# A change to a kernel

A Trainium2 kernel in Tile. Each change is traced through the code before it is run; then its result is given, and at the end why.

## The inputs

From the reference program:

~~~python
D_MODEL = 1024
BATCH = 1
SEQ = 512
DEPTH = 2
DEC_BATCH = 8
DEC_SEQ = 1
PAST_LEN = 4096
PAGE_SIZE = 128
EXPAND = 2
D_A = D_MODEL
D_B = D_MODEL
D_AB = D_A + D_B
CONV_A_WIDTH = 31
CONV_B_WIDTH = 3
D_C = EXPAND * D_MODEL
N_C_HEADS = 8
C_HEAD_DIM = D_C // N_C_HEADS
CHUNK = 128
N_EVEN = (DEPTH + 1) // 2
N_ODD = DEPTH // 2
AB_SPLITS = (D_A, 2 * D_A, 2 * D_A + D_B, 2 * D_A + 2 * D_B, 2 * D_A + 3 * D_B)
AB_IN = 2 * D_A + 3 * D_B + D_AB
C_IN = 3 * D_C
DEEPNORM_ALPHA = (2 * DEPTH) ** 0.25
DEEPNORM_BETA = (8 * DEPTH) ** -0.25
LN_EPS = 1e-5
kernel_name = "hybrid_conformer_shortconv_chunkgmlp_decode_step"
_drawn_inputs = setup_inputs
def setup_inputs(seed: int = 0) -> dict:
    key = jax.random.key(seed)
    ks = jax.random.split(key, 20)
    f32 = jnp.float32
    nrm = lambda k, shape, s: jax.random.normal(k, shape, f32) * s
    return {
        "x_prompt": nrm(ks[0], (BATCH, SEQ, D_MODEL), 1.0),
        "x_sample": nrm(ks[1], (DEC_BATCH, DEC_SEQ, D_MODEL), 1.0),
        "cache_conv_a": nrm(ks[2], (N_EVEN, DEC_BATCH, CONV_A_WIDTH - 1, D_A), 0.5),
        "cache_conv_b": nrm(ks[3], (N_EVEN, DEC_BATCH, CONV_B_WIDTH - 1, D_B), 1.0),
        "w_in_ab": nrm(ks[4], (N_EVEN, D_MODEL, AB_IN), D_MODEL ** -0.5),
        "conv_a_w": nrm(ks[5], (N_EVEN, CONV_A_WIDTH, D_A), CONV_A_WIDTH ** -0.5),
        "conv_a_b": nrm(ks[6], (N_EVEN, D_A), 0.02),
        "norm_a_g": 1.0 + nrm(ks[7], (N_EVEN, D_A), 0.05),
        "norm_a_b": nrm(ks[8], (N_EVEN, D_A), 0.02),
        "conv_b_w": nrm(ks[9], (N_EVEN, CONV_B_WIDTH, D_B), CONV_B_WIDTH ** -0.5),
        "w_out_ab": nrm(ks[10], (N_EVEN, D_AB, D_MODEL), DEEPNORM_BETA * D_AB ** -0.5),
        "w_in_c": nrm(ks[11], (N_ODD, D_MODEL, C_IN), D_MODEL ** -0.5),
        "w_s_c": nrm(ks[12], (N_ODD, N_C_HEADS, CHUNK, CHUNK), CHUNK ** -0.5),
        "b_s_c": 1.0 + nrm(ks[13], (N_ODD, N_C_HEADS, CHUNK), 0.1),
        "norm_v_g": 1.0 + nrm(ks[14], (N_ODD, D_C), 0.05),
        "norm_v_b": nrm(ks[15], (N_ODD, D_C), 0.02),
        "w_out_c": nrm(ks[16], (N_ODD, D_C, D_MODEL), DEEPNORM_BETA * D_C ** -0.5),
        "ln_g": 1.0 + nrm(ks[17], (DEPTH, D_MODEL), 0.05),
        "ln_b": nrm(ks[18], (DEPTH, D_MODEL), 0.02),
    }
def setup_inputs(seed=0):
    import zlib
    import numpy as np
    out = dict(_drawn_inputs(seed))
    spreads = {}
    factors = {'conv_a_b': 8.0, 'norm_a_g': 8.0, 'norm_a_b': 31.193, 'b_s_c': 3.692, 'norm_v_b': 2.752}
    for name, (base, spread) in spreads.items():
        noise = np.random.default_rng([zlib.crc32(name.encode()), seed]).standard_normal(out[name].shape)
        drawn = base * np.exp(spread * noise) if base else spread * noise
        out[name] = __import__('jax').numpy.asarray(drawn.astype(out[name].dtype))
    for name, factor in factors.items():
        out[name] = (out[name] * factor).astype(out[name].dtype)
    return out
~~~

## The kernel

This version passes the check below.

~~~python
import math
from contextlib import ExitStack
import concourse.bass as bass
import concourse.tile as tile
from concourse import mybir
from concourse._compat import with_exitstack
from concourse.masks import make_identity
F32 = mybir.dt.float32
F32R = mybir.dt.float32r
AF = mybir.ActivationFunctionType
ALU = mybir.AluOpType
AX = mybir.AxisListType
P = 128
D = 1024
E2 = 2048
SEQ = 512
NS = 8
T = SEQ + NS
TH = T // 2
KT = 8
WA = 31
WB = 3
PADA = WA - 1
PADB = WB - 1
NH = 8
NC = 4
ALPHA = 4.0 ** 0.25
EPS = 1e-5
PA_W = 0
PA_B = 31
PA_G = 32
PA_BB = 33
PB_W = 34
LN0_G, LN0_B, LN1_G, LN1_B = 37, 38, 39, 40
NPA = 41
LEAD = 5
@with_exitstack
def decoder_kernel(
    ctx: ExitStack,
    tc: tile.TileContext,
    xT: bass.AP,
    wu: bass.AP,
    cache_a: bass.AP,
    cache_b: bass.AP,
    pa_in: bass.AP,
    pv_in: bass.AP,
    wsT_in: bass.AP,
    bs_in: bass.AP,
    ws00_in: bass.AP,
    y_out: bass.AP,
    cap_out: bass.AP,
    cas_out: bass.AP,
    cbp_out: bass.AP,
    cbs_out: bass.AP,
    vs_out: bass.AP,
):
    nc = tc.nc
    const = ctx.enter_context(tc.tile_pool(name="const", bufs=1))
    slots = ctx.enter_context(tc.tile_pool(name="slots", bufs=1))
    wpool = ctx.enter_context(tc.tile_pool(name="wpool", bufs=1))
    tpool = ctx.enter_context(tc.tile_pool(name="tpool", bufs=1))
    tiny = ctx.enter_context(tc.tile_pool(name="tiny", bufs=1))
    zps = ctx.enter_context(tc.tile_pool(name="zps", bufs=3, space=bass.MemoryType.PSUM))
    mps = ctx.enter_context(tc.tile_pool(name="mps", bufs=2, space=bass.MemoryType.PSUM))
    def xs_slot(dt, name):
        return slots.tile([P, T], dt, tag="X", name=name, bufs=16)
    def y_slot(dt, name, n=T):
        return slots.tile([P, n], dt, tag="Y", name=name, bufs=17)
    def ab_slot(name):
        return slots.tile([P, T], F32, tag="AB", name=name, bufs=16)
    def tmp(name):
        return tpool.tile([P, T], F32, tag="T", name=name, bufs=9)
    def zt(name):
        return zps.tile([P, 2, 512], F32, tag="z", name=name)
    def mt(name):
        return mps.tile([P, 512], F32, tag="m", name=name)
    def zh(z):
        return z[:, :, :TH]
    def two(t):
        return t.rearrange("p (a b) -> p a b", a=2)
    def hs(h):
        return slice(h * TH, (h + 1) * TH)
    xh, xl = [], []
    for k in range(KT):
        x = tmp(f"x_{k}")
        nc.sync.dma_start(x, xT[:, k, :])
        h = xs_slot(F32R, f"xh_{k}")
        nc.scalar.copy(h, x)
        lo = xs_slot(F32R, f"xl_{k}")
        nc.vector.tensor_tensor(lo, x, h.bitcast(F32), op=ALU.subtract)
        xh.append(h)
        xl.append(lo)
    n_units = wu.shape[0]
    units = []
    def load_unit(wtag=("W", 12)):
        n = len(units)
        raw = wpool.tile([P, KT, P], F32, tag="raw", name=f"raw_{n}", bufs=3)
        nc.sync.dma_start(raw, wu[n])
        hi = wpool.tile([P, KT, P], F32R, tag=wtag[0], name=f"whi_{n}", bufs=wtag[1])
        nc.scalar.copy(hi, raw)
        lo = wpool.tile([P, KT, P], F32R, tag=wtag[0], name=f"wlo_{n}", bufs=wtag[1])
        nc.vector.tensor_tensor(lo, raw, hi.bitcast(F32), op=ALU.subtract)
        units.append((hi, lo))
    EXTRA = set()
    for base in (64, 128):
        EXTRA.update((base + 6, base + 7))
    def unit(n):
        while len(units) < min(n + 1 + LEAD, n_units):
            load_unit(("M", 4) if len(units) in EXTRA else ("W", 12))
        return units[n]
    def mm(ps, w, ah, al, h):
        hi, lo = w
        for k in range(KT):
            for j, (a, b) in enumerate(((hi, ah), (lo, ah), (hi, al))):
                nc.tensor.matmul(
                    ps,
                    a[:, k, :],
                    b[k][:, hs(h)],
                    start=(k == 0 and j == 0),
                    stop=(k == KT - 1 and j == 2),
                )
    def mm2(z, w, ah, al):
        hi, lo = w
        for k in range(KT):
            for h in range(2):
                for j, (a, b) in enumerate(((hi, ah), (lo, ah), (hi, al))):
                    nc.tensor.matmul(
                        z[:, h, :TH],
                        a[:, k, :],
                        b[k][:, hs(h)],
                        start=(k == 0 and j == 0),
                        stop=(k == KT - 1 and j == 2),
                    )
    unit(0)
    pa = const.tile([P, KT, NPA], F32, name="pa")
    nc.gpsimd.dma_start(pa, pa_in)
    pv = const.tile([P, 2 * KT, 2], F32, name="pv")
    nc.gpsimd.dma_start(pv, pv_in)
    ws00 = const.tile([P, NH], F32, name="ws00")
    nc.gpsimd.dma_start(ws00, ws00_in)
    ones_d = const.tile([P, P], F32, name="ones_d")
    nc.gpsimd.memset(ones_d, 1.0 / D)
    ident = const.tile([P, P], F32, name="ident")
    make_identity(nc, ident)
    eps = const.tile([P, 1], F32, name="eps")
    nc.gpsimd.memset(eps, EPS)
    neg_half = const.tile([P, NS], F32, name="neg_half")
    nc.gpsimd.memset(neg_half, -0.5)
    xs = []
    for j in range(2):
        t = wpool.tile([P, 4, NS, WA], F32, tag="M", name=f"xs_{j}", bufs=4)
        nc.gpsimd.dma_start(t, cache_a[:, 4 * j : 4 * j + 4])
        xs.append(t)
    xb = tiny.tile([P, KT, NS, WB], F32, name="xb")
    nc.gpsimd.dma_start(xb, cache_b)
    cA, sB = [], []
    apads, chs = [], []
    BG = 100000
    def background():
        return tc.high_priority(-BG)
    def conv_pair(pair):
        with background():
            for i in pair:
                nc.scalar.activation(
                    cA[i][:, :SEQ],
                    apads[i][:, 0:SEQ],
                    AF.Identity,
                    scale=pa[:, i, PA_W : PA_W + 1],
                    bias=pa[:, i, PA_B : PA_B + 1],
                )
            for j in range(1, WA):
                for i in pair:
                    nc.vector.scalar_tensor_tensor(
                        cA[i][:, :SEQ],
                        apads[i][:, j : j + SEQ],
                        pa[:, i, PA_W + j : PA_W + j + 1],
                        cA[i][:, :SEQ],
                        op0=ALU.mult,
                        op1=ALU.add,
                    )
    n = 0
    for i in range(KT):
        z = zt(f"z_gate{i}")
        mm2(z, unit(n), xh, xl)
        n += 1
        sg = tmp(f"sg_{i}")
        nc.scalar.activation(two(sg), zh(z), AF.Sigmoid)
        z = zt(f"z_val{i}")
        mm2(z, unit(n), xh, xl)
        n += 1
        ap = y_slot(F32, f"apad_{i}", PADA + T)
        apads.append(ap)
        nc.gpsimd.memset(ap[:, :PADA], 0.0)
        nc.vector.tensor_tensor(two(ap[:, PADA:]), zh(z), two(sg), op=ALU.mult)
        nc.gpsimd.tensor_copy(xs[i // 4][:, i % 4, :, PADA], ap[:, PADA + SEQ :])
        nc.gpsimd.dma_start(cap_out[:, i, :], ap[:, SEQ : SEQ + PADA])
        cA.append(ab_slot(f"cA_{i}"))
        if i % 2 == 1:
            conv_pair((i - 1, i))
        z = zt(f"z_c{i}")
        mm2(z, unit(n), xh, xl)
        n += 1
        c = tmp(f"c_{i}")
        nc.scalar.copy(two(c), zh(z))
        z = zt(f"z_h{i}")
        mm2(z, unit(n), xh, xl)
        n += 1
        ch = y_slot(F32, f"ch_{i}", PADB + T)
        chs.append(ch)
        nc.gpsimd.memset(ch[:, :PADB], 0.0)
        nc.vector.tensor_tensor(two(ch[:, PADB:]), zh(z), two(c), op=ALU.mult)
        nc.gpsimd.tensor_copy(xb[:, i, :, PADB], ch[:, PADB + SEQ :])
        nc.gpsimd.dma_start(cbp_out[:, i, :], ch[:, SEQ : SEQ + PADB])
        s = ab_slot(f"sB_{i}")
        sB.append(s)
        nc.scalar.mul(s[:, :SEQ], ch[:, 0:SEQ], pa[:, i, PB_W : PB_W + 1])
        for j in range(1, WB):
            nc.vector.scalar_tensor_tensor(
                s[:, :SEQ],
                ch[:, j : j + SEQ],
                pa[:, i, PB_W + j : PB_W + j + 1],
                s[:, :SEQ],
                op0=ALU.mult,
                op1=ALU.add,
            )
    nc.gpsimd.dma_start(cbs_out, xb)
    prodb = tmp("prodb")[:, : KT * NS * WB].rearrange("p (a b c) -> p a b c", a=KT, b=NS)
    nc.vector.tensor_tensor(
        prodb,
        xb,
        pa[:, :, None, PB_W : PB_W + WB].to_broadcast([P, KT, NS, WB]),
        op=ALU.mult,
    )
    sbs = tiny.tile([P, KT, NS], F32, name="sbs")
    nc.vector.tensor_reduce(sbs, prodb, axis=AX.X, op=ALU.add)
    for i in range(KT):
        nc.gpsimd.tensor_copy(sB[i][:, SEQ:], sbs[:, i, :])
    with background():
        for j in range(2):
            nc.gpsimd.dma_start(cas_out[:, 4 * j : 4 * j + 4], xs[j])
            proda = wpool.tile([P, 4, NS, WA], F32, tag="M", name=f"proda_{j}", bufs=4)
            nc.vector.tensor_tensor(
                proda,
                xs[j],
                pa[:, 4 * j : 4 * j + 4, None, PA_W : PA_W + WA].to_broadcast([P, 4, NS, WA]),
                op=ALU.mult,
            )
            cas = tiny.tile([P, 4, NS], F32, name=f"cas_{j}")
            nc.vector.tensor_reduce(cas, proda, axis=AX.X, op=ALU.add)
            for i in range(4 * j, 4 * j + 4):
                nc.scalar.activation(
                    cA[i][:, SEQ:], cas[:, i - 4 * j, :], AF.Identity, bias=pa[:, i, PA_B : PA_B + 1]
                )
    def col_stats(dst, src, func, bias=0.0):
        for h in range(2):
            m = mt("st")
            nc.tensor.matmul(m[:, :TH], ones_d, src[:, hs(h)], start=True, stop=True)
            nc.scalar.activation(dst[:, hs(h)], m[:, :TH], func, bias=bias)
    with background():
        tot = tmp("tot_a")
        nc.vector.tensor_tensor(tot, cA[0], cA[1], op=ALU.add)
        for i in range(2, KT):
            nc.vector.tensor_tensor(tot, tot, cA[i], op=ALU.add)
        mean = tmp("mean_a")
        col_stats(mean, tot, AF.Copy)
        ssq = None
        for i in range(KT):
            nc.vector.tensor_tensor(cA[i], cA[i], mean, op=ALU.subtract)
            sq = tmp(f"sq_a{i}")
            nc.scalar.activation(sq, cA[i], AF.Square)
            if ssq is None:
                ssq = sq
            else:
                nc.vector.tensor_tensor(ssq, ssq, sq, op=ALU.add)
        rstd = tmp("rstd_a")
        col_stats(rstd, ssq, AF.Sqrt, bias=eps)
        nc.vector.reciprocal(rstd, rstd)
        for i in range(KT):
            nc.vector.tensor_tensor(cA[i], cA[i], rstd, op=ALU.mult)
            nc.scalar.activation(
                cA[i],
                cA[i],
                AF.Silu,
                scale=pa[:, i, PA_G : PA_G + 1],
                bias=pa[:, i, PA_BB : PA_BB + 1],
            )
    for i in range(KT):
        z = zt(f"z_post{i}")
        mm2(z, unit(n), xh, xl)
        n += 1
        nc.vector.tensor_tensor(two(sB[i]), zh(z), two(sB[i]), op=ALU.mult)
    def gated(br, tag):
        nonlocal n
        yh, yl = [], []
        for i in range(KT):
            z = zt(f"z_g{tag}{i}")
            mm2(z, unit(n), xh, xl)
            n += 1
            g = tmp(f"silu_{tag}{i}")
            nc.scalar.activation(two(g), zh(z), AF.Silu)
            nc.vector.tensor_tensor(g, g, br[i], op=ALU.mult)
            h = y_slot(F32R, f"yh_{tag}{i}")
            nc.scalar.copy(h, g)
            lo = y_slot(F32R, f"yl_{tag}{i}")
            nc.vector.tensor_tensor(lo, g, h.bitcast(F32), op=ALU.subtract)
            yh.append(h)
            yl.append(lo)
        return yh, yl
    yh, yl = gated(sB, "b")
    res = []
    for d in range(KT):
        xr = tmp(f"xr_{d}")
        nc.sync.dma_start(xr, xT[:, d, :])
        z = zt(f"z_o{d}")
        mm2(z, unit(n), yh, yl)
        n += 1
        r = ab_slot(f"r_{d}")
        nc.vector.scalar_tensor_tensor(two(r), two(xr), ALPHA, zh(z), op0=ALU.mult, op1=ALU.add)
        res.append(r)
    yh, yl = gated(cA, "a")
    def out_half(base, h, yh, yl, res, lnc, done):
        c = hs(h)
        tot = tpool.tile([P, TH], F32, tag="S", name=f"tot_{base}_{h}", bufs=4)
        for d in range(KT):
            z = zt(f"z_p{base}_{h}_{d}")
            mm(z[:, 0, :TH], unit(base + d), yh, yl, h)
            nc.vector.tensor_tensor(res[d][:, c], z[:, 0, :TH], res[d][:, c], op=ALU.add)
            if d == 1:
                nc.vector.tensor_tensor(tot, res[0][:, c], res[1][:, c], op=ALU.add)
            elif d > 1:
                nc.vector.tensor_tensor(tot, tot, res[d][:, c], op=ALU.add)
        def norm():
            m = mt(f"mean_{base}_{h}")
            nc.tensor.matmul(m[:, :TH], ones_d, tot, start=True, stop=True)
            ssq = None
            for d in range(KT):
                nc.vector.tensor_tensor(res[d][:, c], res[d][:, c], m[:, :TH], op=ALU.subtract)
                sq = tpool.tile([P, TH], F32, tag="S", name=f"sq_{base}_{h}_{d}", bufs=4)
                nc.scalar.activation(sq, res[d][:, c], AF.Square)
                if ssq is None:
                    ssq = sq
                else:
                    nc.vector.tensor_tensor(ssq, ssq, sq, op=ALU.add)
            m = mt(f"var_{base}_{h}")
            nc.tensor.matmul(m[:, :TH], ones_d, ssq, start=True, stop=True)
            rstd = tpool.tile([P, TH], F32, tag="S", name=f"rstd_{base}_{h}", bufs=4)
            nc.scalar.activation(rstd, m[:, :TH], AF.Sqrt, bias=eps)
            nc.vector.reciprocal(rstd, rstd)
            for d in range(KT):
                nc.vector.tensor_tensor(res[d][:, c], res[d][:, c], rstd, op=ALU.mult)
                nc.scalar.activation(
                    res[d][:, c],
                    res[d][:, c],
                    AF.Identity,
                    scale=pa[:, d, lnc : lnc + 1],
                    bias=pa[:, d, lnc + 1 : lnc + 2],
                )
                done(d, h)
        return norm
    x1h = [None] * KT
    x1l = [None] * KT
    def split_x1(d, h):
        c = hs(h)
        if h == 0:
            x1h[d] = xs_slot(F32R, f"x1h_{d}")
            x1l[d] = xs_slot(F32R, f"x1l_{d}")
        nc.scalar.copy(x1h[d][:, c], res[d][:, c])
        nc.vector.tensor_tensor(
            x1l[d][:, c], res[d][:, c], x1h[d][:, c].bitcast(F32), op=ALU.subtract
        )
    out_half(n, 0, yh, yl, res, LN0_G, split_x1)()
    out_half(n, 1, yh, yl, res, LN0_G, split_x1)()
    n += KT
    wt = wpool.tile([P, NH, P], F32, tag="M", name="wt", bufs=4)
    nc.gpsimd.dma_start(wt, wsT_in)
    bs = wpool.tile([P, NH, P], F32, tag="M", name="bs", bufs=4)
    nc.gpsimd.dma_start(bs, bs_in)
    nc.gpsimd.affine_select(
        wt, wt, pattern=[[0, NH], [1, P]], compare_op=ALU.is_ge, fill=0.0, base=0, channel_multiplier=-1
    )
    NV = 2 * KT
    NVF = 6
    vt = [None] * NV
    vtok = [None] * NV
    vs = tiny.tile([P, NV, NS], F32, name="vs")
    stats = tiny.tile([P, NC, NV, 6], F32, name="stats")
    def v_evac(i, ps, h):
        nc.scalar.activation(vt[i][:, hs(h)], ps, AF.Gelu_apprx_tanh)
    def v_tok(i):
        nc.gpsimd.tensor_copy(vs[:, i, :], vt[i][:, SEQ:])
        m = mt(f"vt_{i}")
        for c in range(NC):
            nc.tensor.transpose(m[:, c * P : (c + 1) * P], vt[i][:, c * P : (c + 1) * P], ident)
        t = ab_slot(f"vtok_{i}")
        nc.scalar.copy(t[:, :SEQ], m)
        for c in range(NC):
            nc.vector.bn_stats(stats[:, c, i, :], t[:, c * P : (c + 1) * P])
        vtok[i] = t
    for i in range(0, NVF, 2):
        z = zt(f"z_v{i}_0")
        for j in range(2):
            mm(z[:, j, :TH], unit(n + i + j), x1h, x1l, 0)
            vt[i + j] = y_slot(F32, f"v_{i + j}")
            v_evac(i + j, z[:, j, :TH], 0)
    for i in range(0, NVF, 2):
        z = zt(f"z_v{i}_1")
        for j in range(2):
            mm(z[:, j, :TH], unit(n + i + j), x1h, x1l, 1)
            v_evac(i + j, z[:, j, :TH], 1)
            if i + j > 0:
                v_tok(i + j - 1)
    for i in range(NVF, NV):
        z = zt(f"z_v{i}")
        mm2(z, unit(n + i), x1h, x1l)
        vt[i] = y_slot(F32, f"v_{i}")
        nc.scalar.activation(two(vt[i]), zh(z), AF.Gelu_apprx_tanh)
        v_tok(i - 1)
    n += NV
    mix = [None] * NV
    def u_units(g0):
        nonlocal n
        gu = []
        for i in range(g0, g0 + 4):
            z = zt(f"z_u{i}")
            mm2(z, unit(n), x1h, x1l)
            n += 1
            t = tmp(f"gu_{i}")
            nc.scalar.activation(two(t), zh(z), AF.Gelu_apprx_tanh)
            gu.append(t)
            if i == 0:
                v_finish()
        return gu
    mv = tiny.tile([P, NC, 2], F32, name="mv")
    rs = tiny.tile([P, NC], F32, name="rs")
    mixs = tiny.tile([P, NV, NS], F32, name="mixs")
    rowsum = wpool.tile([P, NH, P], F32, tag="M", name="rowsum", bufs=4)
    def v_finish():
        v_tok(NV - 1)
        for c in range(NC):
            nc.vector.bn_aggr(mv[:, c, :], stats[:, c, :, :].rearrange("p a b -> p (a b)"))
        nc.vector.tensor_scalar_add(rs, mv[:, :, 1], EPS)
        nc.gpsimd.tensor_tensor(rs, rs, neg_half[:, :NC], op=ALU.pow)
        for i in range(NV):
            for c in range(NC):
                nc.vector.tensor_scalar(
                    vtok[i][:, c * P : (c + 1) * P],
                    vtok[i][:, c * P : (c + 1) * P],
                    mv[:, c, 0:1],
                    rs[:, c : c + 1],
                    op0=ALU.subtract,
                    op1=ALU.mult,
                )
        for j in range(2):
            m = mt(f"rows_{j}")
            nc.tensor.matmul(
                m, ones_d, wt[:, 4 * j : 4 * j + 4, :].rearrange("p a b -> p (a b)"), start=True, stop=True
            )
            nc.scalar.mul(
                rowsum[:, 4 * j : 4 * j + 4, :].rearrange("p a b -> p (a b)"), m, float(D)
            )
        ssum = tiny.tile([P, NS], F32, name="ssum")
        nc.vector.tensor_reduce(ssum, vs.rearrange("p a b -> p b a"), axis=AX.X, op=ALU.add)
        m = mt("vs_mean")
        nc.tensor.matmul(m[:, :NS], ones_d, ssum, start=True, stop=True)
        smean = tiny.tile([P, NS], F32, name="smean")
        nc.vector.tensor_scalar_mul(smean, m[:, :NS], 0.5)
        bc = lambda t: t[:, None, :].to_broadcast([P, NV, NS])
        nc.vector.tensor_tensor(vs, vs, bc(smean), op=ALU.subtract)
        vq = tmp("vq")[:, : NV * NS].rearrange("p (a b) -> p a b", a=NV)
        nc.vector.tensor_tensor(vq, vs, vs, op=ALU.mult)
        qsum = tiny.tile([P, NS], F32, name="qsum")
        nc.vector.tensor_reduce(qsum, vq.rearrange("p a b -> p b a"), axis=AX.X, op=ALU.add)
        m = mt("vs_var")
        nc.tensor.matmul(m[:, :NS], ones_d, qsum, start=True, stop=True)
        srs = tiny.tile([P, NS], F32, name="srs")
        nc.vector.tensor_scalar(srs, m[:, :NS], 0.5, EPS, op0=ALU.mult, op1=ALU.add)
        nc.gpsimd.tensor_tensor(srs, srs, neg_half, op=ALU.pow)
        nc.vector.tensor_tensor(vs, vs, bc(srs), op=ALU.mult)
        pb = lambda j: pv[:, :, j : j + 1].to_broadcast([P, NV, NS])
        nc.vector.tensor_tensor(vs, vs, pb(0), op=ALU.mult)
        nc.vector.tensor_tensor(vs, vs, pb(1), op=ALU.add)
        nc.gpsimd.dma_start(vs_out, vs)
        four = lambda t: t.rearrange("p (a c) b -> p a c b", c=2)
        nc.vector.tensor_tensor(
            four(mixs), four(vs), ws00[:, :, None, None].to_broadcast([P, NH, 2, NS]), op=ALU.mult
        )
        nc.vector.tensor_tensor(
            four(mixs), four(mixs), bs[:, :, None, 0:1].to_broadcast([P, NH, 2, NS]), op=ALU.add
        )
    def mix_unit(i):
        h = i // 2
        cm = tpool.tile([P, P], F32, tag="cm", name=f"cm_{i}", bufs=2)
        nc.vector.scalar_tensor_tensor(
            cm, rowsum[:, h, :], pv[:, i, 1:2], bs[:, h, :], op0=ALU.mult, op1=ALU.add
        )
        m = mt(f"mix_{i}")
        for c in range(NC):
            nc.tensor.matmul(
                m[:, c * P : (c + 1) * P], vtok[i][:, c * P : (c + 1) * P], wt[:, h, :], start=True, stop=True
            )
        t = tmp(f"mix_{i}")
        nc.vector.scalar_tensor_tensor(
            t[:, :SEQ].rearrange("p (c t) -> p c t", c=NC),
            m.rearrange("p (c t) -> p c t", c=NC),
            pv[:, i, 0:1],
            cm[:, None, :].to_broadcast([P, NC, P]),
            op0=ALU.mult,
            op1=ALU.add,
        )
        nc.gpsimd.tensor_copy(t[:, SEQ:], mixs[:, i, :])
        mix[i] = t
    def c_group(g0):
        nonlocal n
        gu = u_units(g0)
        for i in range(g0, g0 + 4):
            mix_unit(i)
            nc.vector.tensor_tensor(mix[i], mix[i], gu[i - g0], op=ALU.mult)
        for i in range(g0, g0 + 4):
            z = zt(f"z_gc{i}")
            mm2(z, unit(n), x1h, x1l)
            n += 1
            g = tmp(f"silu_c{i}")
            nc.scalar.activation(two(g), zh(z), AF.Silu)
            nc.vector.tensor_tensor(g, g, mix[i], op=ALU.mult)
            h = y_slot(F32R, f"y1h_{i}")
            nc.scalar.copy(h, g)
            lo = y_slot(F32R, f"y1l_{i}")
            nc.vector.tensor_tensor(lo, g, h.bitcast(F32), op=ALU.subtract)
            yh.append(h)
            yl.append(lo)
    yh, yl = [], []
    c_group(0)
    c_group(4)
    res = []
    for d in range(KT):
        z = zt(f"z_q{d}")
        mm2(z, unit(n), yh, yl)
        n += 1
        r = ab_slot(f"r1_{d}")
        nc.vector.scalar_tensor_tensor(
            two(r), two(x1h[d].bitcast(F32)), ALPHA, zh(z), op0=ALU.mult, op1=ALU.add
        )
        nc.vector.scalar_tensor_tensor(
            r, x1l[d].bitcast(F32), ALPHA, r, op0=ALU.mult, op1=ALU.add
        )
        res.append(r)
    yh, yl = [], []
    c_group(8)
    c_group(12)
    def store(d, h):
        nc.sync.dma_start(y_out[:, d, hs(h)], res[d][:, hs(h)])
    out_half(n, 0, yh, yl, res, LN1_G, store)()
    out_half(n, 1, yh, yl, res, LN1_G, store)()
def _units(w, e0, e1):
    w = w[:, e0:e1]
    n = (e1 - e0) // P
    return w.reshape(KT, P, n, P).transpose(2, 1, 0, 3)
def _chan(a, n):
    a = a.reshape(a.shape[:-1] + (n, P))
    k = a.ndim
    return a.transpose((k - 1, k - 2) + tuple(range(k - 2)))
def kernel(**inputs):
    import numpy as np
    import concourse.bacc as bacc
    from concourse.bass_utils import run_bass_kernel_spmd
    a = {k: np.asarray(v) for k, v in inputs.items()}
    x = np.concatenate([a["x_prompt"][0], a["x_sample"][:, 0]], axis=0)
    xT = _chan(x, KT)
    wab, woab = a["w_in_ab"][0], a["w_out_ab"][0]
    wc, woc = a["w_in_c"][0], a["w_out_c"][0]
    val, gate = _units(wab, 0, D), _units(wab, D, 2 * D)
    post, pre = _units(wab, 2 * D, 3 * D), _units(wab, 3 * D, 4 * D)
    hh, ga, gb = _units(wab, 4 * D, 5 * D), _units(wab, 5 * D, 6 * D), _units(wab, 6 * D, 7 * D)
    first = np.stack([gate, val, pre, hh], axis=1).reshape(4 * KT, P, KT, P)
    u, v, g = _units(wc, 0, E2), _units(wc, E2, 2 * E2), _units(wc, 2 * E2, 3 * E2)
    parts = [first, post, gb, _units(woab[D:], 0, D), ga, _units(woab[:D], 0, D), v]
    for half in range(2):
        for q in range(2):
            s = slice(8 * half + 4 * q, 8 * half + 4 * q + 4)
            parts += [u[s], g[s]]
        parts.append(_units(woc[half * D : (half + 1) * D], 0, D))
    wu = np.concatenate(parts, axis=0)
    ca = _chan(a["cache_conv_a"][0], KT)
    ca = np.concatenate([ca, np.zeros(ca.shape[:3] + (1,), ca.dtype)], axis=3)
    cb = _chan(a["cache_conv_b"][0], KT)
    cb = np.concatenate([cb, np.zeros(cb.shape[:3] + (1,), cb.dtype)], axis=3)
    pa = np.concatenate(
        [
            a["conv_a_w"][0],
            a["conv_a_b"],
            a["norm_a_g"],
            a["norm_a_b"],
            a["conv_b_w"][0],
            a["ln_g"][0:1],
            a["ln_b"][0:1],
            a["ln_g"][1:2],
            a["ln_b"][1:2],
        ],
        axis=0,
    )
    pa = _chan(pa, KT)
    pv = _chan(np.concatenate([a["norm_v_g"], a["norm_v_b"]], axis=0), 2 * KT)
    wsT = a["w_s_c"][0].transpose(2, 0, 1)
    bs = np.broadcast_to(a["b_s_c"][0][None], (P, NH, P))
    ws00 = np.broadcast_to(a["w_s_c"][0][:, 0, 0][None], (P, NH))
    ins = {
        "xT": xT, "wu": wu, "cache_a": ca, "cache_b": cb, "pa": pa, "pv": pv,
        "wsT": wsT, "bs": bs, "ws00": ws00,
    }
    outs = {
        "y": (P, KT, T),
        "cap": (P, KT, PADA),
        "cas": (P, KT, NS, WA),
        "cbp": (P, KT, PADB),
        "cbs": (P, KT, NS, WB),
        "vs": (P, 2 * KT, NS),
    }
    nc = bacc.Bacc("TRN2", target_bir_lowering=False, num_devices=1)
    arrays, args = {}, []
    for name, arr in ins.items():
        arr = np.ascontiguousarray(arr)
        arrays[f"in_{name}"] = arr
        args.append(nc.dram_tensor(f"in_{name}", arr.shape, F32, kind="ExternalInput").ap())
    for name, shape in outs.items():
        args.append(nc.dram_tensor(f"out_{name}", shape, F32, kind="ExternalOutput").ap())
    with tile.TileContext(nc) as tc:
        decoder_kernel(tc, *args)
    r = run_bass_kernel_spmd(nc, [arrays], core_ids=[0]).results[0]
    y = r["out_y"].transpose(2, 1, 0).reshape(T, D)
    back = lambda t, w: t.transpose(2, 3, 1, 0).reshape(NS, w, D)
    return (
        y[None, :SEQ],
        y[SEQ:, None, :],
        r["out_cap"].transpose(2, 1, 0).reshape(1, 1, PADA, D),
        back(r["out_cas"], WA)[None, :, 1:],
        r["out_cbp"].transpose(2, 1, 0).reshape(1, 1, PADB, D),
        back(r["out_cbs"], WB)[None, :, 1:],
        r["out_vs"].transpose(2, 1, 0).reshape(1, NS, 1, E2),
    )
~~~

## The check

Each version is built for the chip and then run in the instruction-level simulator with its race detector on. The run must end, and the outputs must be finite and agree with the reference within bounds. A version can fail by a data race, a semaphore race, a deadlock, NaN or inf, wrong values, a read of memory that it has not written, or a refusal by the build. The simulator fills memory that was never written with NaN and refuses most reads of bytes that still belong to an earlier tile. Tile gives a tile its slot at its first write; tiles of one tag take their slots in the order in which the code first writes them, while other ready work may be reordered; a deadlock over slots is found when the kernel is built.

## Change 1, to the kernel above

~~~diff
--- before.py
+++ after.py
@@ -60,14 +60,15 @@
     wpool = ctx.enter_context(tc.tile_pool(name="wpool", bufs=1))
     tpool = ctx.enter_context(tc.tile_pool(name="tpool", bufs=1))
     tiny = ctx.enter_context(tc.tile_pool(name="tiny", bufs=1))
-    zps = ctx.enter_context(tc.tile_pool(name="zps", bufs=3, space=bass.MemoryType.PSUM))
+    cps = ctx.enter_context(tc.tile_pool(name="cps", bufs=2, space=bass.MemoryType.PSUM))
+    zps = ctx.enter_context(tc.tile_pool(name="zps", bufs=2, space=bass.MemoryType.PSUM))
     mps = ctx.enter_context(tc.tile_pool(name="mps", bufs=2, space=bass.MemoryType.PSUM))
     def xs_slot(dt, name):
         return slots.tile([P, T], dt, tag="X", name=name, bufs=16)
     def y_slot(dt, name, n=T):
         return slots.tile([P, n], dt, tag="Y", name=name, bufs=17)
     def ab_slot(name):
-        return slots.tile([P, T], F32, tag="AB", name=name, bufs=16)
+        return slots.tile([P, T], F32, tag="AB", name=name, bufs=8)
     def tmp(name):
         return tpool.tile([P, T], F32, tag="T", name=name, bufs=9)
     def zt(name):
@@ -99,8 +100,10 @@
         hi = wpool.tile([P, KT, P], F32R, tag=wtag[0], name=f"whi_{n}", bufs=wtag[1])
         nc.scalar.copy(hi, raw)
         lo = wpool.tile([P, KT, P], F32R, tag=wtag[0], name=f"wlo_{n}", bufs=wtag[1])
-        nc.vector.tensor_tensor(lo, raw, hi.bitcast(F32), op=ALU.subtract)
+        eng = nc.gpsimd if n in ON_POOL else nc.vector
+        eng.tensor_tensor(lo, raw, hi.bitcast(F32), op=ALU.subtract)
         units.append((hi, lo))
+    ON_POOL = {n for n in range(1, 56) if n % 2}
     EXTRA = set()
     for base in (64, 128):
         EXTRA.update((base + 6, base + 7))
@@ -160,24 +163,24 @@
         return tc.high_priority(-BG)
     def conv_pair(pair):
         with background():
+            acc = {}
             for i in pair:
-                nc.scalar.activation(
-                    cA[i][:, :SEQ],
-                    apads[i][:, 0:SEQ],
-                    AF.Identity,
-                    scale=pa[:, i, PA_W : PA_W + 1],
-                    bias=pa[:, i, PA_B : PA_B + 1],
-                )
+                acc[i] = cps.tile([P, SEQ], F32, tag="cv", name=f"acc_{i}")
+                nc.scalar.mul(acc[i], apads[i][:, 0:SEQ], pa[:, i, PA_W : PA_W + 1])
             for j in range(1, WA):
                 for i in pair:
                     nc.vector.scalar_tensor_tensor(
-                        cA[i][:, :SEQ],
+                        acc[i],
                         apads[i][:, j : j + SEQ],
                         pa[:, i, PA_W + j : PA_W + j + 1],
-                        cA[i][:, :SEQ],
+                        acc[i],
                         op0=ALU.mult,
                         op1=ALU.add,
                     )
+            for i in pair:
+                nc.scalar.activation(
+                    cA[i][:, :SEQ], acc[i], AF.Identity, bias=pa[:, i, PA_B : PA_B + 1]
+                )
     n = 0
     for i in range(KT):
         z = zt(f"z_gate{i}")
@@ -211,7 +214,7 @@
         nc.vector.tensor_tensor(two(ch[:, PADB:]), zh(z), two(c), op=ALU.mult)
         nc.gpsimd.tensor_copy(xb[:, i, :, PADB], ch[:, PADB + SEQ :])
         nc.gpsimd.dma_start(cbp_out[:, i, :], ch[:, SEQ : SEQ + PADB])
-        s = ab_slot(f"sB_{i}")
+        s = slots.tile([P, T], F32, tag="SB", name=f"sB_{i}", bufs=8)
         sB.append(s)
         nc.scalar.mul(s[:, :SEQ], ch[:, 0:SEQ], pa[:, i, PB_W : PB_W + 1])
         for j in range(1, WB):
@@ -623,7 +626,7 @@
         args.append(nc.dram_tensor(f"in_{name}", arr.shape, F32, kind="ExternalInput").ap())
     for name, shape in outs.items():
         args.append(nc.dram_tensor(f"out_{name}", shape, F32, kind="ExternalOutput").ap())
-    with tile.TileContext(nc) as tc:
+    with tile.TileContext(nc, schedule_with_timeline_sim=True) as tc:
         decoder_kernel(tc, *args)
     r = run_bass_kernel_spmd(nc, [arrays], core_ids=[0]).results[0]
     y = r["out_y"].transpose(2, 1, 0).reshape(T, D)
~~~

### Trace

1. Hunks in order.
- Pools: `cps` is new in PSUM with `bufs=2`, `zps` goes from 3 to 2, and `mps` stays at 2. Tag `AB` in `slots` goes from `bufs=16` to `bufs=8`.
- `load_unit`: the `lo` subtraction runs on `nc.gpsimd` for odd n in 1..55. `ON_POOL` is a new name.
- `conv_pair`: the accumulator moves from `cA[i][:, :SEQ]` to a PSUM tile, tag `cv`. The bias moves to a final activation.
- `sB_{i}` leaves tag `AB` for a new tag `SB` with `bufs=8`.
- `TileContext` gets `schedule_with_timeline_sim=True`.

2. PSUM space. `zt` is `[P, 2, 512]` F32, which is 4096 bytes or 2 banks. `mt` and `acc` are 2048 bytes, 1 bank each. Before the change: 3*2 + 2 = 8 banks. After it: 2*1 + 2*2 + 2*1 = 8 banks. It fits exactly.

3. SBUF space. A `[P, T]` F32 tile is 520*4 = 2080 bytes. Before, AB held 16*2080 = 33280. After, AB and SB hold 8*2080 + 8*2080 = 33280. Nothing else in SBUF changes size, so the total equals that of the passing kernel. The limit is not moved.

4. `ON_POOL`. Is it bound before use? `ON_POOL = {...}` is executed after `def load_unit` and before `unit(0)`, the first call. The closure resolves. The pool operands are `lo`, `raw`, `hi`, all SBUF tiles in `wpool`; no PSUM operand reaches GpSimd. The arithmetic is an fp32 subtraction into F32R, of the same shapes as on VectorE. It closes.

5. Convolution accumulator. The first write of `acc[i]` is `nc.scalar.mul(acc[i], apads[i][:, 0:SEQ], ...)` over all 512 columns. Each later step reads `acc[i]` (PSUM) and `apads` (SBUF) with a `[P, 1]` SBUF scalar. The Trainium skill's PSUM page allows a VectorE instruction one PSUM tensor input and asks for 4-byte writes; both hold here. For pair (0, 1): tap 0 comes from ScalarE, taps 1 to 30 from VectorE, then `cA[i][:, :SEQ]` = acc + bias. The sum is the same up to fp32 order of addition. Each acc tile has its own bank, so no other engine's tile shares it.

6. Slots of `cv`. Pair (2, 3) needs `acc_0` and `acc_1` released, and the last reader of each is the pair's Identity activation. That activation writes `cA_0` or `cA_1`, the first tiles of AB, whose slots are free. The last pair (6, 7) fills `cA_6` and `cA_7`, AB tiles 7 and 8. With `bufs=8` all eight fit. No cycle arises here.

7. Slots of `SB`. `sB_0..7` take eight slots and no later tile uses the tag. This closes, but the eight slots are never handed to anyone else. In the old code those slots returned to AB for `r_0..7`. The question is whether AB with 8 suffices for what follows.

8. AB after the conv. The first writes in code order are `cA_0..7`, then `r_0..7`, then `vtok_0..15`, then `r1_0..7`. `r_0` is tile 9, so it needs the slot of one `cA`. The last reader of `cA[0]` is `nc.vector.tensor_tensor(g, g, br[i], op=ALU.mult)` in `gated(cA, "a")`. That call stands after the loop that writes all `r_d`.

9. Can the scheduler run the `gated(cA, "a")` work before the `r_d` loop? The product reads `g`, which is Silu of `z_ga0`. `z_ga0` is of tag `z`, and the tiles of that tag are first written in code order, so `z_o0..z_o7` come before it. With `zps` at 2, `z_o0` and `z_o1` are filled and `z_o2` needs `z_o0` released. The reader that releases `z_o0` is `nc.vector.scalar_tensor_tensor(two(r), two(xr), ALPHA, zh(z), ...)`, the first write of `r_0`.

10. The cycle in full: `r_0` waits for the `cA_0` slot; `cA_0` waits for the read of `silu_a0`; that waits for `z_ga0`; `z_ga0` waits behind `z_o2`; `z_o2` waits for `z_o0`; `z_o0` waits for `r_0`. Every edge is a printed dependency, or a slot of a tag whose order is fixed. Even three z buffers would not break it, since eight `z_o` tiles precede `z_ga0`. Tag `T` also holds `xr_d` ahead of `silu_a0`, which adds pressure and relieves nothing.

11. Does the background priority alter it? `cA` is written and normalised at low priority, yet it must hold its slots until `gated` reads it. Priority changes when ready work runs, not which slot is free. If `r_0` could come before `cA_0` the order would differ, but first writes of one tag follow the code, and all of `cA` is written first.

12. A second, independent case. `v_tok` writes `vtok_0..15`, all in AB. Their readers after `bn_stats` are in `v_finish` and `mix_unit`. `v_finish` first needs `stats` of all 16, including `v_tok(NV - 1)`. `vtok_8` would need `vtok_0` released, but `vtok_0` is still to be read by `tensor_scalar` with `mv`, aggregated from all 16, and by the matmul of `mix_unit(0)`. Sixteen tiles are live at once with eight slots, so this part also cannot proceed.

13. A third case. `r1_0..7` are allocated while `vtok_8..15` are still waiting for `c_group(8)` and `c_group(12)`; that is 16 live tiles again.

14. The flag `schedule_with_timeline_sim=True`: what it does lies outside the printed lines. A different ordering policy cannot free a slot in the cycle of step 10, since each edge is forced.

15. Weighing. The PSUM accumulator, the GpSimd subtraction and the memory totals all close. The slot cycle of step 10 is met first and is certain on any schedule; steps 12 and 13 repeat it later. A deadlock over slots is found when the kernel is built. The forecast is a deadlock on tag `AB`, with `r_0` waiting for `cA_0`.

Verdict before the run: it deadlocks (chance of passing: 2 in 100).

### Result

The version deadlocked.

~~~text
DeadlockException: Deadlock detected!
Tile r_0_3458 (needed by I-3459, InstTensorScalarPtr from kernel.py::321) is waiting for a slot of tag 'AB' of pool 'slots' (bufs=8); all of that tag's slots are held by cA_0_297, cA_1_536, cA_2_841, cA_3_1080, cA_4_1385, cA_5_1624, cA_6_1929, cA_7_2168.
Tile z_o2_3521 (needed by I-3528, InstMatmult from kernel.py::130) is waiting for a slot of tag 'z' of pool 'zps' (bufs=2); all of that tag's slots are held by z_o0_3403, z_o1_3462.
Tile whi_56_3583 (needed by I-3584, InstTensorCopy from kernel.py::101) is waiting for a slot of tag 'W' of pool 'wpool' (bufs=12); all of that tag's slots are held by whi_50_3218, whi_51_3280, whi_52_3342, whi_53_3406, whi_54_3465, whi_55_3524, wlo_50_3220, wlo_51_3282, wlo_52_3344, wlo_53_3408, wlo_54_3467, wlo_55_3526.
Tile raw_59_3758 (needed by I-3759, InstDMACopy from kernel.py::99) is waiting for a slot of tag 'raw' of pool 'wpool' (bufs=3); all of that tag's slots are held by raw_56_3581, raw_57_3640, raw_58_3699.
If the tiles on a line above must be live at the same time, raise bufs= for their tag or give some of them another tag.
  line 629, in kernel: with tile.TileContext(nc, schedule_with_timeline_sim=True) as tc:
~~~

## Trying a fix

Step 10 found this: the message has `r_0` waiting on tag `AB` (`bufs=8`), held by `cA_0` to `cA_7`, and `z_o2` behind `z_o0` and `z_o1`. Step 12's `vtok` shortage needs mending too; alternate `AB` and `SB`, since 16 slots suffice in all.

~~~diff
--- before.py
+++ after.py
@@ -68,6 +68,6 @@
     def y_slot(dt, name, n=T):
         return slots.tile([P, n], dt, tag="Y", name=name, bufs=17)
-    def ab_slot(name):
-        return slots.tile([P, T], F32, tag="AB", name=name, bufs=8)
+    def ab_slot(name, tag="AB"):
+        return slots.tile([P, T], F32, tag=tag, name=name, bufs=8)
     def tmp(name):
         return tpool.tile([P, T], F32, tag="T", name=name, bufs=9)
@@ -318,5 +318,5 @@
         mm2(z, unit(n), yh, yl)
         n += 1
-        r = ab_slot(f"r_{d}")
+        r = ab_slot(f"r_{d}", "SB")
         nc.vector.scalar_tensor_tensor(two(r), two(xr), ALPHA, zh(z), op0=ALU.mult, op1=ALU.add)
         res.append(r)
@@ -395,5 +395,5 @@
         for c in range(NC):
             nc.tensor.transpose(m[:, c * P : (c + 1) * P], vt[i][:, c * P : (c + 1) * P], ident)
-        t = ab_slot(f"vtok_{i}")
+        t = ab_slot(f"vtok_{i}", "AB" if i < KT else "SB")
         nc.scalar.copy(t[:, :SEQ], m)
         for c in range(NC):
~~~

`SB` now carries `sB`, `r`, then `vtok_8` to `vtok_15`; `AB` carries `cA`, `vtok_0` to `vtok_7`, then `r1`. Each group of eight has its last reads before the next group's first write in code order, so both tags close. The space total stays at sixteen tiles of 2080 bytes. What remains is a fault hidden behind the deadlock, in the PSUM accumulator, the GpSimd subtraction or the changed schedule; none is visible in the printed lines. Chance of passing: 86 in 100.

The patched version passed the check.

The pass confirms that sixteen slots, eight in `AB` and eight in `SB`, carry every group in turn; the patched version was not run on a chip. It cures the fault: the waits of steps 10, 12 and 13 are gone. No line of the change is given up, though a tile can now take a slot of its own tag only. Returning `sB` to `AB` with `bufs=16` would also supply the slots, but would give up the separate tag. The `r` and `vtok` hunks were run only together.

## Why change 1 failed

The stated check gives two parts of the deciding rule: a tile gets its slot at its first write, and tiles of one tag are first written in code order. The third part is that a slot is freed only after the last access to its tile, here a read, and the message shows `cA_0` to `cA_7` still holding theirs. In the passing kernel `AB` had 16 slots, and the eight of `sB` were free for `r` after `gated(sB, "b")`. The other waits in the message, on `W` and `raw`, are consequences of the stalled output loop.

On a chip. The build stops while the instructions are being ordered, so no program exists and nothing reaches a chip.

The trace in hindsight. The forecast was right, and steps 9 and 10 decided it. Step 14 left the scheduler flag open; the result shows that it did not avoid the cycle. The shortages of steps 12 and 13 were not reached by the failing run, and no run shows either alone. The patched version has neither: `vtok_0..7` take `AB`, `vtok_8..15` take `SB` after `r_0..7` are dead, and `r1_0..7` take the `AB` slots of `vtok_0..7`.

To carry over. When tiles are moved out of a shared tag and its `bufs` lowered, list every later tile that reused the slots of the part moved out, and check that its new slot is released by a reader that does not stand behind that tile's own first write.
